# A change to a kernel

A Trainium2 kernel in raw Bass. Each change is traced through the code before it is run; then its result is given, and at the end why.

## The inputs

From the reference program:

~~~python
D_MODEL = 1024
BATCH = 1
SEQ = 512
DEPTH = 2
DEC_BATCH = 8
DEC_SEQ = 16
PAST_LEN = 256
CHUNK = 64
Q_BLOCK = 128
N_EVEN = (DEPTH + 1) // 2
N_ODD = DEPTH // 2
ALPHA = (2 * DEPTH) ** 0.25
BETA = (8 * DEPTH) ** -0.25
EPS = 1e-5
NEG_INF = -1e30
MLA_HEADS = 8
Q_LORA = 256
KV_LORA = 128
MLA_NOPE_DIM = 64
MLA_ROPE_DIM = 32
MLA_QK_DIM = MLA_NOPE_DIM + MLA_ROPE_DIM
MLA_V_DIM = 64
MLA_ROPE_THETA = 10000.0
MLA_W = MLA_HEADS * MLA_V_DIM
DIFF_HEADS = 4
DIFF_HD = 64
DIFF_ROT = DIFF_HD // 4
ROPE_THETA = 500000.0
DIFF_W = DIFF_HEADS * 2 * DIFF_HD
SB_HEADS = 16
SB_HD = 64
SB_W = SB_HEADS * SB_HD
EVEN_SECTIONS = (Q_LORA, KV_LORA, MLA_ROPE_DIM, MLA_W, DIFF_W, DIFF_W, DIFF_W, DIFF_W)
EVEN_IN = Q_LORA + KV_LORA + MLA_ROPE_DIM + MLA_W + 4 * DIFF_W
EVEN_OUT = MLA_W + DIFF_W
DV_START = Q_LORA + KV_LORA + MLA_ROPE_DIM + MLA_W + 2 * DIFF_W
kernel_name = 'hybrid_stream_mla_diff_stickbreak_step'
~~~

The reference program's inputs, by name, type and shape:

~~~text
x_prompt: float32 [1, 512, 1024]
x_sample: float32 [8, 16, 1024]
cache_mla_ckv: float32 [1, 8, 256, 128]
cache_mla_krope: float32 [1, 8, 256, 32]
cache_diff_k: float32 [1, 8, 256, 4, 2, 64]
cache_diff_v: float32 [1, 8, 256, 4, 128]
cache_sb_k: float32 [1, 8, 256, 16, 64]
cache_sb_v: float32 [1, 8, 256, 16, 64]
w_in_even: float32 [1, 1024, 2976]
q_norm_g: float32 [1, 256]
w_uq: float32 [1, 256, 768]
kv_norm_g: float32 [1, 128]
w_uk: float32 [1, 128, 8, 64]
w_uv: float32 [1, 128, 8, 64]
diff_lambda_q: float32 [1, 2, 64]
diff_lambda_k: float32 [1, 2, 64]
diff_subln_g: float32 [1, 128]
w_out_even: float32 [1, 1024, 1024]
ln_even_g: float32 [1, 1024]
ln_even_b: float32 [1, 1024]
w_in_odd: float32 [1, 1024, 4096]
w_out_odd: float32 [1, 1024, 1024]
ln_odd_g: float32 [1, 1024]
ln_odd_b: float32 [1, 1024]
~~~

## The kernel

This version passes the check below. Parts that the changes do not touch are left out, as marked.

~~~python
from contextlib import ExitStack
import math
import numpy as np
import concourse.bass as bass
from concourse import mybir
F32 = mybir.dt.float32
BF16 = mybir.dt.bfloat16
ALU = mybir.AluOpType
ACT = mybir.ActivationFunctionType
AX_X = mybir.AxisListType.X
P = 128
D = 1024
KD = D // P
SEQ, STREAMS, NEW, PAST = 512, 8, 16, 256
PT_TILES = SEQ // P
TILES = PT_TILES + 1
S_TILE = PT_TILES
TOK = TILES * P
KEYS = PAST + NEW
CKV_SLOTS = 5
MASKS = 2 * P + NEW
SMALL = 13
ALPHA = 4 ** 0.25
EPS = 1e-5
MH, NOPE, ROT, MV = 8, 64, 32, 64
QK = NOPE + ROT
QL, KVL = 256, 128
SEC_A = QL + KVL + ROT
DH, HD, DROT = 4, 64, 16
MLA_W = MH * MV
DIFF_W = DH * 2 * HD
LAM_INIT = 0.8 - 0.6 * math.exp(-0.3 * 0)
MLA_SCALE = QK ** -0.5
HEAD_SCALE = HD ** -0.5
GROUPS, GH = 4, 4
GW = GH * HD
DIFF_ROWS = DH * NEW
def pipeline(steps, fillers, after=None, ahead=None):
    jobs, done = [], 0
    turns = len(steps) + 3
    for job in (ahead(steps[0]) if ahead else []):
        jobs.append(job)
    for i in range(turns):
        if i < len(steps):
            jobs.append(("score", steps[i]))
            if steps[i][0] == "D":
                jobs.append(("score2", steps[i]))
            if ahead and i + 1 < len(steps):
                jobs += ahead(steps[i + 1])
        if 1 <= i <= len(steps):
            jobs.append(("weigh", steps[i - 1]))
        want = len(fillers) * (i + 1) // turns
        jobs += fillers[done:want]
        done = want
        if 2 <= i < len(steps) + 2:
            jobs.append(("turn", steps[i - 2]))
        if 3 <= i:
            jobs.append(("value", steps[i - 3]))
            jobs += after(steps[i - 3]) if after else []
    return jobs
def make_schedule():
    tiles = range(TILES)
    jobs = [("xT", 0, t, h) for t in tiles for h in range(2)]
    jobs += [("A", t) for t in tiles] + [("rms",)]
    jobs += [("G", t) for t in tiles]
    jobs += [("latT", t) for t in tiles]
    for t in tiles:
        jobs += [("uq", t, 0), ("uq", t, 1), ("uqrope", t)]
        if t:
            jobs += [("qT", t - 1, 0), ("qT", t - 1, 1)]
    jobs += [("kn", h) for h in range(MH)]
    jobs += [("qT", S_TILE, 0), ("qT", S_TILE, 1)]
    jobs += [("vm", t) for t in range(PT_TILES)] + [("wukT", 0), ("wukT", 1)] + [("qa", 0), ("qa", 1)]
    fill = later_projections(tiles)
    steps = [("M", t, h) for t in range(PT_TILES) for h in range(MH)] + [("MS", b) for b in range(STREAMS)]
    jobs += pipeline(steps, fill, ahead=lambda s: [("cacheT",) + s] if s[0] == "MS" else [])
    jobs += [("om",), ("qblocks",)]
    steps = [("D", t, h) for t in range(PT_TILES) for h in range(DH)] + [("DS", b) for b in range(STREAMS)]
    jobs += pipeline(
        steps, [("ogT", t, 0) for t in tiles],
        ahead=lambda s: [("cacheT",) + s + (k,) for k in range(2)] if s[0] == "DS" else [],
        after=lambda s: [("post", s[1]), ("ogT", s[1], 1)] if s[0] == "D" and s[2] == DH - 1 else [])
    jobs += [("od",), ("post", S_TILE), ("ogT", S_TILE, 1)]
    for t in tiles:
        jobs += [("out", 0, t, 0), ("out", 0, t, 1), ("ln", 0, t)]
        if t:
            jobs += [("xT", 1, t - 1, 0), ("xT", 1, t - 1, 1)]
    jobs += [("xT", 1, S_TILE, 0), ("xT", 1, S_TILE, 1)]
    def project(g):
        js = [("kv", g, 0)]
        for t in tiles[1:]:
            js += [("kv", g, t), ("kT", g, t - 1)]
        js += [("q", g, 0), ("kT", g, S_TILE), ("q", g, 1), ("qs", g), ("gblocks", g)]
        return js + [("g", g, t) for t in range(PT_TILES)] + [("gs", g)]
    jobs += project(0)
    for g in range(GROUPS):
        steps = [("B", g, t, h) for t in range(PT_TILES) for h in range(GH)]
        steps += [("BS", g, p) for p in range(STREAMS // 2)]
        jobs += pipeline(
            steps, project(g + 1) if g + 1 < GROUPS else [],
            ahead=lambda s: [("cacheT",) + s + (k,) for k in range(2)] if s[0] == "BS" else [],
            after=lambda s: [("oT", s[1], s[2])] if s[0] == "B" and s[3] == GH - 1 else [])
    for t in tiles:
        jobs += [("out", 1, t, 0), ("out", 1, t, 1), ("ln", 1, t)]
    return jobs
def later_projections(tiles):
    names = [("dq", t) for t in tiles] + [("dk", t) for t in tiles]
    fill = []
    for n, job in enumerate(names):
        fill.append(job)
        if n:
            kind, t = names[n - 1]
            fill.append((kind + "T", t))
    fill += [("dv", 0), ("dkT", S_TILE)]
    return fill + [("dv", t) for t in tiles[1:]] + [("gd", t) for t in tiles]
BANKS = {"proj": 2, "score": 2, "turn": 3, "value": 1}
RING_OF = {}
for _k in ("A", "G", "uq", "kn", "vm", "qa", "dq", "dk", "dv", "gd", "om", "out", "kv", "q", "qs", "g", "gs"):
    RING_OF[_k] = "proj"
for _k in ("xT", "latT", "qT", "wukT", "dqT", "dkT", "cacheT", "turn", "ogT", "od", "kT", "oT"):
    RING_OF[_k] = "turn"
for _k in ("score", "score2"):
    RING_OF[_k] = "score"
RING_OF["value"] = "value"
def assign_banks(schedule):
    uses = {r: 0 for r in BANKS}
    where = {}
    for job in schedule:
        ring = RING_OF.get(job[0])
        if ring:
            n = uses[ring]
            where[job] = (f"{ring}{n % BANKS[ring]}", n // BANKS[ring] + 1)
            uses[ring] = n + 1
    return where
def turn_blocks(step):
    if step[0] in ("M", "D"):
        return [(j * P, P) for j in range(step[1] + 1)]
    if step[0] == "B":
        return [(j * P, P) for j in range(step[2] + 1)]
    return [(0, P), (P, P), (PAST, NEW)]
def width(step):
    a, n = turn_blocks(step)[-1]
    return a + n
def trunk_kernel(nc, a, out):
    schedule = make_schedule()
    where = assign_banks(schedule)
    steps = [j[1] for j in schedule if j[0] == "score"]
# ... lines 148 to 151 left out
    def sem(name):
        return ctx.enter_context(nc.semaphore(name))
    def alloc(stack, name, shape, dt=F32):
        return stack.enter_context(nc.sbuf_tensor(name, [P] + shape, dt))
    with ctx:
        def sb(name, shape, dt=F32):
            return alloc(ctx, name, shape, dt)
        x_sb = sb("x_sb", [TILES, D])
        xT = sb("xT", [KD, TOK])
        w_sb = sb("w_sb", [2, KD, 512])
# ... lines 162 to 181 left out
        dv = alloc(l0, "dv", [TILES, DIFF_W])
        diffT = alloc(l0, "diffT", [2, DH, TOK])
        mlaK = alloc(l0, "mlaK", [MH, SEQ])
        vm = alloc(l0, "vm", [PT_TILES, MLA_W])
        uq = alloc(l0, "uq", [2, MH * QK])
# ... lines 187 to 211 left out
        qa = flat(work8)[:, 0:1024].rearrange("p (b n) -> p b n", b=STREAMS)
# ... lines 213 to 227 left out
        kv = alloc(l1, "kv", [2, TILES, 2 * GW])
# ... lines 229 to 233 left out
        oT = alloc(l1, "oT", [KD, TOK])
        qblk1 = alloc(l1, "qblk1", [2, STREAMS, 2, GH * NEW])
        k_c = alloc(l1, "k_c", [4, 2, GW])
        v_c = alloc(l1, "v_c", [4, 2, GW])
        newv1 = alloc(l1, "newv1", [4, GW])
        k_cT = alloc(l1, "k_cT", [4, 2, PAST])
        soft = alloc(l1, "soft", [2, 512])
        cum = alloc(l1, "cum", [512])
        ones = alloc(l1, "ones", [512])
        gains1 = flat(xT)[:, 0:2 * D].rearrange("p (a b) -> p a b", a=2)
        l1.close()
        bank = {f"{r}{i}": ctx.enter_context(nc.psum_tensor(f"{r}{i}", [P, 512], F32))
                for r in BANKS for i in range(BANKS[r])}
        filled = {b: sem(f"filled_{b}") for b in bank}
        drained = {b: sem(f"drained_{b}") for b in bank}
        consts_in, small_in, x_in, xres_in = sem("consts_in"), sem("small_in"), sem("x_in"), sem("xres_in")
        gains_in, gains1_in = sem("gains_in"), sem("gains1_in")
        w_in = [sem(f"w_in{i}") for i in range(3)]
        ckv_in = [sem(f"ckv_in{i}") for i in range(CKV_SLOTS)]
        kr_in, newckv_in = sem("kr_in"), sem("newckv_in")
        dk_in = [sem(f"dk_in{i}") for i in range(2)]
        dv_in = [sem(f"dv_in{i}") for i in range(2)]
        kc_in = [sem(f"kc_in{i}") for i in range(4)]
        vc_in = [sem(f"vc_in{i}") for i in range(4)]
        rms_done, uq_done, rot_done = sem("rms_done"), sem("uq_done"), sem("rot_done")
        setup_done = sem("setup_done")
        blocks_done = sem("blocks_done")
        max_done, weigh_done = sem("max_done"), sem("weigh_done")
# ... lines 262 to 272 left out
        def ps(job):
            return bank[where[job][0]]
        def wait_filled(eng, job):
            eng.wait_ge(filled[where[job][0]], where[job][1])
        def wait_drained(eng, job):
            eng.wait_ge(drained[where[job][0]], where[job][1])
        def wait_bank(eng, job):
            b, n = where[job]
            if n > 1:
                eng.wait_ge(drained[b], n - 1)
        def tok(t):
            return slice(t * P, (t + 1) * P)
        def new(b):
            return slice(SEQ + b * NEW, SEQ + (b + 1) * NEW)
        def ordinal(kinds, pick=lambda j: True):
            js = [j for j in schedule if j[0] in kinds and pick(j)]
            return {j: i + 1 for i, j in enumerate(js)}
# ... lines 290 to 298 left out
        stick_no = {s: i + 1 for i, s in enumerate(sb_steps)}
        def wcols(w, c0, n):
            return w.rearrange("(k p) c -> p k c", p=P)[:, :, c0:c0 + n]
        w0 = a["w_in_even"].rearrange("a k c -> (a k) c")
# ... lines 303 to 320 left out
        ckv_s = out[8].rearrange("a b q c -> (a b q) c")
        kr_s = out[9].rearrange("a b q c -> (a b q) c")
        dk_s = out[10].rearrange("a b q n i d -> (a b q) (n i d)")
        dv_s = out[11].rearrange("a b q n d -> (a b q) (n d)")
        sk_s = out[12].rearrange("a b q n d -> (a b q) (n d)")
        sv_s = out[13].rearrange("a b q n d -> (a b q) (n d)")
        block = ctx.enter_context(nc.Block())
        @block.sync
        def _(sp):
            C_Q, C_G0 = SEC_A + MLA_W, SEC_A
            for t in range(TILES):
                src = x_p[:, t, :] if t < PT_TILES else x_s
                sp.dma_start(x_sb[:, t, :], src).then_inc(x_in, 16)
                if t == 0:
                    sp.dma_start(ident[:, :], a["c_ident"]).then_inc(consts_in, 16)
            sp.dma_start(w_sb[:, 0, :, 0:SEC_A], wcols(w0, 0, SEC_A)).then_inc(w_in[0], 16)
            sp.dma_start(w_sb[:, 1, :, :], wcols(w0, C_G0, MLA_W)).then_inc(w_in[1], 16)
            sp.dma_start(probs[:, 0, 0:MASKS], a["c_masks"]).then_inc(small_in, 16)
            for buf, name in ((sel, "c_sel"), (sign, "c_sign")):
                sp.dma_start(buf[:, :], a[name]).then_inc(small_in, 16)
            sp.dma_start(ropem[:, :, :], a["c_ropem"]).then_inc(small_in, 16)
            sp.dma_start(roped[:, :, :], a["c_roped"]).then_inc(small_in, 16)
            for buf, src in ((g_q, a["q_norm_g"]), (g_kv, a["kv_norm_g"]), (g_sub, a["diff_subln_g"])):
                sp.dma_start(buf[:, :], src.rearrange("a c -> (a c)").partition_broadcast(P)).then_inc(small_in, 16)
            sp.dma_start(lam4[:, 0:2, :], a["diff_lambda_q"].rearrange("a i d -> (a i) d").partition_broadcast(P)).then_inc(small_in, 16)
            sp.dma_start(lam4[:, 2:4, :], a["diff_lambda_k"].rearrange("a i d -> (a i) d").partition_broadcast(P)).then_inc(small_in, 16)
            sp.dma_start(w_uq[:, :, :], a["w_uq"].rearrange("a (k p) c -> p (a k) c", p=P)).then_inc(small_in, 16)
            sp.dma_start(w_uk[:, :], a["w_uk"].rearrange("a c h n -> (a c) (h n)")).then_inc(small_in, 16)
            sp.dma_start(w_uv[:, :], a["w_uv"].rearrange("a c h n -> (a c) (h n)")).then_inc(small_in, 16)
            sp.dma_start(kr_c[:, 2 * ROT:].rearrange("p (b r) -> p b r", r=ROT), kr_cache).then_inc(kr_in, 16)
            for b in range(CKV_SLOTS):
                sp.dma_start(ckv_c[:, b, :, :], ckv_cache[:, b, :, :]).then_inc(ckv_in[b], 16)
            def load_diff_k(b):
                sp.dma_start(dk_c[:, b % 2, :, :], dk_cache[:, b, :, :]).then_inc(dk_in[b % 2], 16)
            def load_diff_v(b):
                sp.dma_start(dv_c[:, b % 2, :, :], dv_cache[:, b, :, :]).then_inc(dv_in[b % 2], 16)
                if b == 0:
                    sp.wait_ge(stored_dv, 16)
                sp.dma_start(newv[0:NEW, b % 2, :], dv_s[b * NEW:(b + 1) * NEW, :]).then_inc(dv_in[b % 2], 16)
            def load_stick_k(g, b):
                sp.dma_start(k_c[:, b % 4, :, :], sk_cache[:, b, :, g * GW:(g + 1) * GW]).then_inc(kc_in[b % 4], 16)
            def load_stick_v(g, b):
                sp.dma_start(v_c[:, b % 4, :, :], sv_cache[:, b, :, g * GW:(g + 1) * GW]).then_inc(vc_in[b % 4], 16)
                if b == 0:
                    sp.wait_ge(stored_v[g], 16)
                sp.dma_start(newv1[0:NEW, b % 4, :],
                             sv_s[b * NEW:(b + 1) * NEW, g * GW:(g + 1) * GW]).then_inc(vc_in[b % 4], 16)
# ... lines 368 to 371 left out
            for job in schedule:
                kind = job[0]
                if job in w_next:
                    slot, w, c0 = w_next[job]
                    wait_filled(sp, job)
                    sp.dma_start(w_sb[:, slot, :, :], wcols(w, c0, 512)).then_inc(w_in[slot], 16)
                if kind == "latT" and job[1] == S_TILE:
                    sp.wait_ge(stored_ckv, 16 * 2)
                    sp.dma_start(newckv[0:NEW, :, :], out[8].rearrange("a b q c -> q (a b) c")).then_inc(newckv_in, 16)
                if kind == "value" and job[1][0] == "MS":
                    b = job[1][1]
                    wait_filled(sp, job)
                    if b + CKV_SLOTS < STREAMS:
                        sp.dma_start(ckv_c[:, b, :, :], ckv_cache[:, b + CKV_SLOTS, :, :]).then_inc(ckv_in[b], 16)
                if job == last_m:
                    for t in range(TILES):
                        src = x_p[:, t, :] if t < PT_TILES else x_s
                        sp.dma_start(x_sb[:, t, :], src).then_inc(xres_in, 16)
                    for b in range(2):
                        load_diff_k(b)
                        load_diff_v(b)
                if job == ("om",):
                    wait_filled(sp, job)
                    for i, name in enumerate(("ln_even_g", "ln_even_b")):
                        sp.dma_start(gains[:, i, :], a[name].rearrange("a c -> (a c)").partition_broadcast(P)).then_inc(gains_in, 16)
                if kind == "cacheT" and job[1] == "DS" and job[3] == 1 and job[2] + 2 < STREAMS:
                    wait_filled(sp, job)
                    load_diff_k(job[2] + 2)
                if kind == "value" and job[1][0] == "DS" and job[1][1] + 2 < STREAMS:
                    wait_filled(sp, job)
                    load_diff_v(job[1][1] + 2)
                if job == ("out", 0, S_TILE, 1):
                    wait_filled(sp, job)
                    sp.dma_start(w_sb[:, 1, :, 0:GW], wcols(w1, D, GW)).then_inc(w_in[1], 16)
                    sp.dma_start(w_sb[:, 1, :, GW:], wcols(w1, 2 * D, GW)).then_inc(w_in[1], 16)
                    sp.dma_start(w_sb[:, 0, :, 0:GW], wcols(w1, 0, GW)).then_inc(w_in[0], 16)
                    sp.dma_start(w_sb[:, 0, :, GW:], wcols(w1, 3 * D, GW)).then_inc(w_in[2], 16)
                if job == ("xT", 1, S_TILE, 1):
                    wait_drained(sp, job)
# ... lines 411 to 415 left out
                if kind == "kv" and job[2] == S_TILE:
                    wait_filled(sp, job)
                    g = job[1] + 1
                    if g < GROUPS:
                        sp.dma_start(w_sb[:, 1, :, 0:GW], wcols(w1, D + g * GW, GW)).then_inc(w_in[1], 16)
                        sp.dma_start(w_sb[:, 1, :, GW:], wcols(w1, 2 * D + g * GW, GW)).then_inc(w_in[1], 16)
                    else:
                        sp.dma_start(w_sb[:, 1, :, :], wcols(wo[1], 512, 512)).then_inc(w_in[1], 16)
                if kind == "qs" and job[1] + 1 < GROUPS:
                    wait_filled(sp, job)
                    sp.dma_start(w_sb[:, 0, :, 0:GW], wcols(w1, (job[1] + 1) * GW, GW)).then_inc(w_in[0], 16)
                if kind == "gs":
                    wait_filled(sp, job)
                    g = job[1] + 1
                    if g < GROUPS:
                        sp.dma_start(w_sb[:, 0, :, GW:], wcols(w1, 3 * D + g * GW, GW)).then_inc(w_in[2], 16)
                    else:
                        sp.dma_start(w_sb[:, 0, :, :], wcols(wo[1], 0, 512)).then_inc(w_in[0], 16)
                        for i, name in enumerate(("ln_odd_g", "ln_odd_b")):
                            sp.dma_start(gains1[:, i, :], a[name].rearrange("a c -> (a c)").partition_broadcast(P)).then_inc(gains1_in, 16)
# ... lines 436 to 449 left out
        def _(pool):
            nc.gpsimd.memset(minus_half[:, :], -0.5).then_inc(pool_step, 1)
            pool.wait_ge(pool_step, 1)
            total = 0
            for job in schedule:
                kind = job[0]
                if kind == "rms":
                    pool.wait_ge(pow_in, pow_no[job])
                    nc.gpsimd.tensor_tensor(ss[:, 2, :], ss[:, 1, :], minus_half[:, :], ALU.pow).then_inc(pow_out, 1)
                    pool.wait_ge(rms_done, 1)
                    pool.dma_start(ckv_s, lat[:, S_TILE, QL:QL + KVL]).then_inc(stored_ckv, 16)
                    pool.dma_start(kr_s, lat[:, S_TILE, QL + KVL:]).then_inc(stored_ckv, 16)
                    pool.wait_ge(stored_ckv, 32)
                    pool.dma_start(ckv_p, lat[:, 0:PT_TILES, QL:QL + KVL]).then_inc(stored_ckv, 16)
                    pool.dma_start(kr_p, lat[:, 0:PT_TILES, QL + KVL:]).then_inc(stored_ckv, 16)
                elif kind == "dk":
                    t = job[1]
                    pool.wait_ge(rot_done, rot_no[job])
                    pool.dma_start(dk_p[t] if t < PT_TILES else dk_s,
                                   rot[:, (rot_no[job] - 1) % 2, :]).then_inc(stored_rot[(rot_no[job] - 1) % 2], 16)
                elif kind == "dv":
                    t = job[1]
                    wait_drained(pool, job)
                    if t < PT_TILES:
                        total += 16
                        pool.dma_start(dv_p[t], dv[:, t, :]).then_inc(stored, 16)
                    else:
                        pool.dma_start(dv_s, dv[:, t, :]).then_inc(stored_dv, 16)
                elif kind == "post":
                    pool.wait_ge(pow_in, pow_no[job])
                    nc.gpsimd.tensor_tensor(ss[:, 2, 0:DH], ss[:, 1, 0:DH], minus_half[:, 0:DH], ALU.pow).then_inc(pow_out, 1)
                elif kind == "ln":
                    pool.wait_ge(pow_in, pow_no[job])
                    nc.gpsimd.tensor_tensor(rstd[:, :], mv[:, 1:2], minus_half[:, 0:1], ALU.pow).then_inc(pow_out, 1)
                    if job[1] == 1:
                        t = job[2]
                        pool.wait_ge(ln_done, ln_no[job])
                        total += 16
                        pool.dma_start(y_p[t] if t < PT_TILES else y_s, x_sb[:, t, :]).then_inc(stored, 16)
                elif kind == "kv":
                    _, g, t = job
                    wait_drained(pool, job)
                    cols = slice(g * GW, (g + 1) * GW)
                    dk_, dv_ = (sk_p[t], sv_p[t]) if t < PT_TILES else (sk_s, sv_s)
                    pool.dma_start(dk_[:, cols], kv[:, g % 2, t, 0:GW]).then_inc(stored_kv[g % 2], 16)
                    pool.dma_start(dv_[:, cols], kv[:, g % 2, t, GW:]).then_inc(
                        stored_kv[g % 2] if t < PT_TILES else stored_v[g], 16)
            pool.wait_ge(stored, total)
            pool.wait_ge(stored_ckv, 64)
            pool.wait_ge(stored_dv, 16)
            for g in range(GROUPS):
                pool.wait_ge(stored_v[g], 16)
            for i in range(2):
                pool.wait_ge(stored_kv[i], 16 * (2 * TILES - 1) * GROUPS // 2)
            pool.wait_ge(stored_rot[0], 16 * 2)
            pool.wait_ge(stored_rot[1], 16 * 3)
        @block.tensor
        def _(pe):
            def mm(o, l, r, first, last):
                return nc.tensor.matmul(o, l, r, start=first, stop=last)
            def project(job, slot, c0, n, t, src=xT):
                wait_bank(pe, job)
                for k in range(KD):
                    i = mm(ps(job)[:, 0:n], src[:, k, tok(t)], w_sb[:, slot, k, c0:c0 + n], k == 0, k == KD - 1)
                i.then_inc(filled[where[job][0]], 1)
            def transposes(job, pieces):
                wait_bank(pe, job)
                for c0, src in pieces:
                    r, c = src.shape
                    i = nc.tensor.transpose(ps(job)[0:c, c0:c0 + r], src, ident[0:r, 0:r])
                i.then_inc(filled[where[job][0]], 1)
            pe.wait_ge(consts_in, 16)
            for job in schedule:
                kind = job[0]
                done = filled[where[job][0]] if job in where else None
                if kind == "xT":
                    _, layer, t, h = job
                    if layer == 0:
                        pe.wait_ge(x_in, 16 * TILES)
                    else:
                        pe.wait_ge(ln_done, ln_no[("ln", 0, t)])
                    transposes(job, [(i * P, x_sb[:, t, (4 * h + i) * P:(4 * h + i + 1) * P]) for i in range(4)])
                elif kind == "A":
                    if job[1] == 0:
                        pe.wait_ge(w_in[0], 16)
                    for h in range(2):
                        wait_drained(pe, ("xT", 0, job[1], h))
                    project(job, 0, 0, SEC_A, job[1])
                elif kind in ("G", "dq", "dk", "dv", "gd"):
                    slot, n = {"G": (1, 1), "dq": (0, 2), "dk": (1, 2), "dv": (0, 3), "gd": (1, 3)}[kind]
                    pe.wait_ge(w_in[slot], 16 * n)
                    project(job, slot, 0, 512, job[1])
                elif kind == "latT":
# ... lines 543 to 546 left out
                elif kind == "uq":
                    _, t, h = job
                    wait_drained(pe, ("latT", t))
                    pe.wait_ge(small_in, 16 * SMALL)
                    wait_bank(pe, job)
                    n = MH * QK // 2
# ... lines 553 to 565 left out
                elif kind == "vm":
                    wait_bank(pe, job)
                    mm(ps(job)[:, :], latT[:, 2, tok(job[1])], w_uv[:, :], True, True).then_inc(done, 1)
                elif kind == "wukT":
                    transposes(job, [(i * P, w_uk[:, (4 * job[1] + i) * NOPE:(4 * job[1] + i + 1) * NOPE]) for i in range(4)])
                elif kind == "qa":
                    wait_drained(pe, ("wukT", job[1]))
                    wait_drained(pe, ("qT", S_TILE, job[1]))
                    wait_bank(pe, job)
                    for i in range(4):
# ... lines 576 to 603 left out
                elif kind in ("score", "score2"):
# ... lines 605 to 608 left out
                    if s[0] == "M":
                        _, t, h = s
                        for j in range(4):
                            wait_drained(pe, ("kn", h))
                            wait_drained(pe, ("latT", j))
                        for i in range(2):
# ... lines 615 to 617 left out
                    elif s[0] == "MS":
                        b = s[1]
                        wait_drained(pe, ("cacheT",) + s)
                        for i in range(2):
                            wait_drained(pe, ("qa", i))
                        qn, qrb = qa[:, b, :], qr[NOPE:QK, b, :]
                        mm(o[:, 0:PAST], qn, ckv_cT[:, b % 2, :], True, False)
# ... lines 625 to 635 left out
                    elif s[0] == "DS":
                        b = s[1]
                        for i in range(2):
                            wait_drained(pe, ("cacheT",) + s + (i,))
                        wait_drained(pe, ("dkT", S_TILE))
                        pe.wait_ge(blocks_done, blocks_no[("qblocks",)])
                        for h in range(DH):
# ... lines 643 to 654 left out
                    else:
                        _, g, pair = s
                        wait_drained(pe, ("kT", g, S_TILE))
                        pe.wait_ge(blocks_done, blocks_no[("gblocks", g)])
                        for i in range(2):
# ... lines 660 to 685 left out
                elif kind == "value":
# ... lines 687 to 692 left out
                    if s[0] == "M":
                        h = s[2]
                        for j in range(last + 1):
                            wait_drained(pe, ("vm", j))
                            m = mm(o[:, 0:MV], w[:, tok(j)], vm[:, j, h * MV:(h + 1) * MV], j == 0, j == last)
                    elif s[0] == "MS":
# ... lines 699 to 703 left out
                    elif s[0] == "D":
                        h = s[2]
                        for j in range(last + 1):
                            wait_drained(pe, ("dv", j))
                            m = mm(o[:, 0:P], w[:, tok(j)], dv[:, j, h * P:(h + 1) * P], j == 0, j == last)
                    elif s[0] == "DS":
# ... lines 710 to 734 left out
                elif kind == "om":
                    wait_drained(pe, ("value", ("MS", STREAMS - 1)))
                    wait_bank(pe, job)
                    for h in range(MH):
                        m = mm(ps(job)[:, h * MV:(h + 1) * MV], o_mlaT[:, h, :], w_uv[:, h * MV:(h + 1) * MV], True, True)
                    m.then_inc(done, 1)
                elif kind == "od":
                    wait_drained(pe, ("value", ("DS", STREAMS - 1)))
                    transposes(job, [(h * P, od_T[:, h, :]) for h in range(DH)])
                elif kind == "ogT":
                    _, t, h = job
                    if h == 0:
                        wait_drained(pe, ("value", ("M", t, MH - 1)) if t < PT_TILES else ("om",))
                    else:
                        pe.wait_ge(post_done, post_no[("post", t)])
                    transposes(job, [(i * P, gates[:, t, (4 * h + i) * P:(4 * h + i + 1) * P]) for i in range(4)])
                elif kind == "out":
                    _, layer, t, h = job
                    if layer == 0:
                        for i in range(2):
                            wait_drained(pe, ("ogT", t, i))
                        pe.wait_ge(w_in[h], 16 * 4)
                    else:
                        if t < PT_TILES:
                            for g in range(GROUPS):
                                wait_drained(pe, ("oT", g, t))
                        else:
                            wait_drained(pe, ("value", ("BS", GROUPS - 1, STREAMS // 2 - 1)))
                        pe.wait_ge(w_in[h], 16 * (5 + GROUPS) if h == 0 else 16 * (5 + 2 * GROUPS))
                    project(job, h, 0, 512, t, xT if layer == 0 else oT)
                elif kind == "kv":
                    _, g, t = job
                    pe.wait_ge(w_in[1], 16 * (6 + 2 * g))
                    for h in range(2):
                        wait_drained(pe, ("xT", 1, t, h))
                    project(job, 1, 0, 2 * GW, t)
                elif kind == "kT":
                    _, g, t = job
                    wait_drained(pe, ("kv", g, t))
                    transposes(job, [(i * P, kv[:, g % 2, t, i * P:(i + 1) * P]) for i in range(2)])
                elif kind in ("q", "qs", "gs"):
                    g = job[1]
# ... lines 777 to 794 left out
                elif kind == "oT":
                    _, g, t = job
                    wait_drained(pe, ("value", ("B", g, t, GH - 1)))
                    transposes(job, [(i * P, g1[:, g % 2, t, i * P:(i + 1) * P]) for i in range(2)])
        @block.scalar
        def _(act):
            steps_done = [0]
            def link(ins):
                steps_done[0] += 1
                ins.then_inc(act_step, 1)
                act.wait_ge(act_step, steps_done[0])
            for job in schedule:
                kind = job[0]
                done = drained[where[job][0]] if job in where else None
                if kind == "xT" and job[3] == 1:
                    wait_filled(act, job)
                    nc.scalar.copy(xT[:, 4:8, tok(job[2])], ps(job)[:, :].rearrange("p (k n) -> p k n", k=4)).then_inc(done, 1)
                elif kind == "A":
                    wait_filled(act, job)
                    nc.scalar.copy(lat[:, job[1], :], ps(job)[:, 0:SEC_A]).then_inc(done, 1)
                elif kind in ("G", "gd"):
                    wait_filled(act, job)
                    c0 = MLA_W * (kind == "gd")
                    nc.scalar.activation(gates[:, job[1], c0:c0 + 512], ps(job)[:, :], ACT.Silu).then_inc(done, 1)
                elif kind == "uq":
                    _, t, h = job
                    wait_filled(act, job)
                    n = MH * QK // 2
                    nc.scalar.copy(uq[:, t % 2, h * n:(h + 1) * n], ps(job)[:, 0:n]).then_inc(done, 1)
                elif kind == "qT":
                    _, t, h = job
# ... lines 826 to 828 left out
                elif kind == "vm":
                    wait_filled(act, job)
                    nc.scalar.copy(vm[:, job[1], :], ps(job)[:, :]).then_inc(done, 1)
                elif kind == "qa":
                    wait_filled(act, job)
# ... lines 834 to 848 left out
                elif kind == "dv":
                    wait_filled(act, job)
                    nc.scalar.copy(dv[:, job[1], :], ps(job)[:, :]).then_inc(done, 1)
                elif kind == "cacheT" and job[1] == "DS" or kind == "cacheT" and job[1] == "BS" and job[4] == 0:
                    wait_filled(act, job)
                    src = ps(job)[:, :].rearrange("p (k n) -> p k n", k=4)
                    if job[1] == "DS":
                        nc.scalar.copy(dk_cT[:, job[2] % 2, :, tok(job[3])], src).then_inc(done, 1)
                    else:
                        nc.scalar.copy(k_cT[:, (2 * job[3]) % 4, :, :].rearrange("p a b -> p (a b)"), ps(job)[:, :]).then_inc(done, 1)
# ... lines 859 to 924 left out
        def _(dve):
            v = nc.vector
            steps_done = [0]
            def link(ins):
                steps_done[0] += 1
                ins.then_inc(dve_step, 1)
                dve.wait_ge(dve_step, steps_done[0])
            def rotate(x1, x2, cos, sin, t1, t2):
                v.tensor_tensor(t1, x1, sin, ALU.mult)
                link(v.tensor_tensor(t2, x2, sin, ALU.mult))
                v.tensor_tensor(x1, x1, cos, ALU.mult)
                link(v.tensor_tensor(x2, x2, cos, ALU.mult))
                link(v.tensor_tensor(x1, x1, t2, ALU.subtract))
                return v.tensor_tensor(x2, x2, t1, ALU.add)
            v.memset(kr_c[:, 0:2 * ROT], 0.0).then_inc(setup_done, 1)
            for job in schedule:
# ... lines 941 to 1050 left out
                elif kind == "weigh" and job[1] in weigh_no:
# ... lines 1052 to 1060 left out
                    elif s[0] == "D":
# ... lines 1062 to 1064 left out
                        v.scalar_tensor_tensor(out=p, in0=p, scalar=coef[:, 0, r:r + 1], in1=p2,
                                               op0=ALU.mult, op1=ALU.add).then_inc(weigh_done, 1)
                    else:
                        v.tensor_scalar(csel[:, s[1] % 2, :], sel[:, :], coef[:, 0, r:r + 1], sign[:, 0:1],
# ... lines 1069 to 1110 left out
                elif kind == "qblocks":
                    wait_drained(dve, ("dqT", S_TILE))
                    link(v.memset(qblk[:, :, :, :], 0.0))
                    for h in range(DH):
# ... lines 1115 to 1119 left out
                elif kind == "post":
                    t = job[1]
                    o = rot[:, t % 2, :]
                    if t < PT_TILES:
                        wait_drained(dve, ("value", ("D", t, DH - 1)))
                    else:
                        wait_drained(dve, ("od",))
                    o3 = o.rearrange("p (h c) -> p h c", h=DH)
                    s3 = sq2.rearrange("p (h c) -> p h c", h=DH)
                    link(v.tensor_tensor(sq2, o, o, ALU.mult))
                    link(v.tensor_reduce(ss[:, 0, 0:DH], s3, AX_X, ALU.add))
                    v.tensor_scalar(ss[:, 1, 0:DH], ss[:, 0, 0:DH], 1.0 / (2 * HD), EPS, ALU.mult, ALU.add).then_inc(pow_in, 1)
                    g_ = gates[:, t, MLA_W:].rearrange("p (h c) -> p h c", h=DH)
                    wait_drained(dve, ("gd", t))
                    link(v.tensor_tensor(g_, g_, g_sub[:, :].unsqueeze(1).broadcast_to([P, DH, 2 * HD]), ALU.mult))
                    dve.wait_ge(pow_out, pow_no[job])
                    link(v.tensor_tensor(o3, o3, ss[:, 2, 0:DH].unsqueeze(2).broadcast_to([P, DH, 2 * HD]), ALU.mult))
                    v.tensor_tensor(g_, g_, o3, ALU.mult).then_inc(post_done, 1)
                elif kind == "out":
                    _, layer, t, h = job
                    wait_filled(dve, job)
                    if layer == 0:
                        dve.wait_ge(xres_in, 16 * TILES)
                    x_ = x_sb[:, t, h * 512:(h + 1) * 512]
                    v.scalar_tensor_tensor(out=x_, in0=x_, scalar=ALPHA, in1=ps(job)[:, :], op0=ALU.mult,
                                           op1=ALU.add).then_inc(done, 1)
                elif kind == "ln":
                    _, layer, t = job
                    gg = gains if layer == 0 else gains1
                    x_ = x_sb[:, t, :]
                    dve.wait_ge(gains_in if layer == 0 else gains1_in, 32)
                    for h in range(2):
                        wait_drained(dve, ("out", layer, t, h))
                    v.bn_stats(bn[:, 0, :], x_[:, 0:512])
                    link(v.bn_stats(bn[:, 1, :], x_[:, 512:]))
                    link(v.bn_aggr(mv[:, :], bn[:, :, :]))
                    v.tensor_scalar(mv[:, 1:2], mv[:, 1:2], EPS, None, ALU.add).then_inc(pow_in, 1)
                    dve.wait_ge(pow_out, pow_no[job])
                    link(v.tensor_scalar(x_, x_, mv[:, 0:1], rstd[:, 0:1], ALU.subtract, ALU.mult))
                    link(v.tensor_tensor(x_, x_, gg[:, 0, :], ALU.mult))
                    v.tensor_tensor(x_, x_, gg[:, 1, :], ALU.add).then_inc(ln_done, 1)
                elif kind == "kT":
                    _, g, t = job
# ... lines 1163 to 1165 left out
                    wait_filled(dve, job)
                    v.tensor_copy(kT[:, g % 2, :, tok(t)], ps(job)[:, 0:2 * P].rearrange("p (k n) -> p k n", k=2)).then_inc(done, 1)
                elif kind == "gblocks":
                    g = job[1]
                    wait_drained(dve, ("qs", g))
                    for h in range(GH):
                        r = slice(HD * (h % 2), HD * (h % 2) + HD)
# ... lines 1173 to 1183 left out
                elif kind == "oT":
                    _, g, t = job
                    wait_filled(dve, job)
                    v.tensor_copy(oT[:, 2 * g:2 * g + 2, tok(t)], ps(job)[:, 0:2 * P].rearrange("p (k n) -> p k n", k=2)).then_inc(done, 1)
_INS = ['x_prompt', 'x_sample', 'cache_mla_ckv', 'cache_mla_krope', 'cache_diff_k', 'cache_diff_v', 'cache_sb_k',
        'cache_sb_v', 'w_in_even', 'q_norm_g', 'w_uq', 'kv_norm_g', 'w_uk', 'w_uv', 'diff_lambda_q',
        'diff_lambda_k', 'diff_subln_g', 'w_out_even', 'ln_even_g', 'ln_even_b', 'w_in_odd', 'w_out_odd',
        'ln_odd_g', 'ln_odd_b']
_OUTS = [(1, SEQ, D), (STREAMS, NEW, D), (1, 1, SEQ, KVL), (1, 1, SEQ, ROT), (1, 1, SEQ, DH, 2, HD),
# ... lines 1193 to 1206 left out
    def rope(rot, theta):
        half = rot // 2
        inv = np.exp(np.float32(-math.log(theta)) * np.arange(half, dtype=np.float32) * np.float32(2.0 / rot))
        ang = pos[:, None] * inv[None, :].astype(np.float32)
        both = np.concatenate([np.cos(ang), np.sin(ang)], 1).astype(np.float32)
        return np.ascontiguousarray(both.reshape(TILES, P, rot).transpose(1, 0, 2))
    return {"c_ident": np.eye(P, dtype=np.float32), "c_masks": masks, "c_sel": sel, "c_sign": sign,
            "c_ropem": rope(ROT, 10000.0), "c_roped": rope(DROT, 500000.0)}
def kernel(**inputs):
# ... lines 1216 to 1219 left out
    for name, x in list((n, inputs[n]) for n in _INS) + list(shape_constants().items()):
        x = np.ascontiguousarray(x)
        arrays[f"in_{name}_dram"] = x
        aps[name] = nc.dram_tensor(f"in_{name}_dram", x.shape, mybir.dt.from_np(x.dtype), kind="ExternalInput").ap()
    outs = [nc.dram_tensor(f"out_{i}_dram", shape, F32, kind="ExternalOutput").ap() for i, shape in enumerate(_OUTS)]
# ... lines 1225 to 1228 left out
~~~

## The check

Each version is built for the chip and then run in the instruction-level simulator with its race detector on. The run must end, and the outputs must be finite and agree with the reference within bounds. A version can fail by a data race, a semaphore race, a deadlock, NaN or inf, wrong values, a read of memory that it has not written, or a refusal by the build. The simulator fills memory that was never written with NaN and refuses most reads of bytes that still belong to an earlier tile.

## Change 1, to the kernel above

~~~diff
--- before.py
+++ after.py
@@ -36,7 +36,7 @@
 GW = GH * HD
 DIFF_ROWS = DH * NEW
 def pipeline(steps, fillers, after=None, ahead=None):
-    jobs, done = [], 0
+    jobs, done, later = [], 0, {}
     turns = len(steps) + 3
     for job in (ahead(steps[0]) if ahead else []):
         jobs.append(job)
@@ -52,12 +52,19 @@
         want = len(fillers) * (i + 1) // turns
         jobs += fillers[done:want]
         done = want
+        jobs += later.pop(i, [])
         if 2 <= i < len(steps) + 2:
             jobs.append(("turn", steps[i - 2]))
         if 3 <= i:
             jobs.append(("value", steps[i - 3]))
-            jobs += after(steps[i - 3]) if after else []
+            for turns_on, job in (after(steps[i - 3]) if after else []):
+                later.setdefault(i + turns_on, []).append(job)
+    for i in sorted(later):
+        jobs += later[i]
     return jobs
+def mingle(prompt, samples):
+    n = len(prompt) // len(samples)
+    return [s for i, one in enumerate(samples) for s in prompt[i * n:(i + 1) * n] + [one]]
 def make_schedule():
     tiles = range(TILES)
     jobs = [("xT", 0, t, h) for t in tiles for h in range(2)]
@@ -72,18 +79,23 @@
     jobs += [("qT", S_TILE, 0), ("qT", S_TILE, 1)]
     jobs += [("vm", t) for t in range(PT_TILES)] + [("wukT", 0), ("wukT", 1)] + [("qa", 0), ("qa", 1)]
     fill = later_projections(tiles)
-    steps = [("M", t, h) for t in range(PT_TILES) for h in range(MH)] + [("MS", b) for b in range(STREAMS)]
+    steps = mingle([("M", t, h) for t in range(PT_TILES) for h in range(MH)], [("MS", b) for b in range(STREAMS)])
     jobs += pipeline(steps, fill, ahead=lambda s: [("cacheT",) + s] if s[0] == "MS" else [])
     jobs += [("om",), ("qblocks",)]
-    steps = [("D", t, h) for t in range(PT_TILES) for h in range(DH)] + [("DS", b) for b in range(STREAMS)]
+    fill = [("ogT", t, 0) for t in range(2)]
+    for t in tiles:
+        fill += [("outp", 0, t, 0), ("outp", 0, t, 1)] + ([("ogT", t + 2, 0)] if t + 2 < TILES else [])
+    steps = mingle([("D", t, h) for t in range(PT_TILES) for h in range(DH)], [("DS", b) for b in range(STREAMS)])
     jobs += pipeline(
-        steps, [("ogT", t, 0) for t in tiles],
+        steps, fill,
         ahead=lambda s: [("cacheT",) + s + (k,) for k in range(2)] if s[0] == "DS" else [],
-        after=lambda s: [("post", s[1]), ("ogT", s[1], 1)] if s[0] == "D" and s[2] == DH - 1 else [])
-    jobs += [("od",), ("post", S_TILE), ("ogT", S_TILE, 1)]
+        after=lambda s: [(0, ("post", s[1])), (2, ("ogT", s[1], 1))] if s[0] == "D" and s[2] == DH - 1 else [])
+    jobs += [("od",), ("post", S_TILE)]
     for t in tiles:
         jobs += [("out", 0, t, 0), ("out", 0, t, 1), ("ln", 0, t)]
-        if t:
+        if t == 0:
+            jobs += [("ogT", S_TILE, 1)]
+        else:
             jobs += [("xT", 1, t - 1, 0), ("xT", 1, t - 1, 1)]
     jobs += [("xT", 1, S_TILE, 0), ("xT", 1, S_TILE, 1)]
     def project(g):
@@ -94,12 +106,13 @@
         return js + [("g", g, t) for t in range(PT_TILES)] + [("gs", g)]
     jobs += project(0)
     for g in range(GROUPS):
-        steps = [("B", g, t, h) for t in range(PT_TILES) for h in range(GH)]
-        steps += [("BS", g, p) for p in range(STREAMS // 2)]
+        steps = mingle([("B", g, t, h) for t in range(PT_TILES) for h in range(GH)],
+                       [("BS", g, p) for p in range(STREAMS // 2)])
+        fill = project(g + 1) if g + 1 < GROUPS else [("outp", 1, t, h) for t in tiles for h in range(2)]
         jobs += pipeline(
-            steps, project(g + 1) if g + 1 < GROUPS else [],
+            steps, fill,
             ahead=lambda s: [("cacheT",) + s + (k,) for k in range(2)] if s[0] == "BS" else [],
-            after=lambda s: [("oT", s[1], s[2])] if s[0] == "B" and s[3] == GH - 1 else [])
+            after=lambda s: [(1, ("oT", s[1], s[2]))] if s[0] == "B" and s[3] == GH - 1 else [])
     for t in tiles:
         jobs += [("out", 1, t, 0), ("out", 1, t, 1), ("ln", 1, t)]
     return jobs
@@ -115,7 +128,7 @@
     return fill + [("dv", t) for t in tiles[1:]] + [("gd", t) for t in tiles]
 BANKS = {"proj": 2, "score": 2, "turn": 3, "value": 1}
 RING_OF = {}
-for _k in ("A", "G", "uq", "kn", "vm", "qa", "dq", "dk", "dv", "gd", "om", "out", "kv", "q", "qs", "g", "gs"):
+for _k in ("A", "G", "uq", "kn", "vm", "qa", "dq", "dk", "dv", "gd", "om", "out", "outp", "kv", "q", "qs", "g", "gs"):
     RING_OF[_k] = "proj"
 for _k in ("xT", "latT", "qT", "wukT", "dqT", "dkT", "cacheT", "turn", "ogT", "od", "kT", "oT"):
     RING_OF[_k] = "turn"
@@ -246,7 +259,8 @@
                 for r in BANKS for i in range(BANKS[r])}
         filled = {b: sem(f"filled_{b}") for b in bank}
         drained = {b: sem(f"drained_{b}") for b in bank}
-        consts_in, small_in, x_in, xres_in = sem("consts_in"), sem("small_in"), sem("x_in"), sem("xres_in")
+        consts_in, small_in, xres_in = sem("consts_in"), sem("small_in"), sem("xres_in")
+        x_in = [sem(f"x_in{t}") for t in range(TILES)]
         gains_in, gains1_in = sem("gains_in"), sem("gains1_in")
         w_in = [sem(f"w_in{i}") for i in range(3)]
         ckv_in = [sem(f"ckv_in{i}") for i in range(CKV_SLOTS)]
@@ -330,7 +344,7 @@
             C_Q, C_G0 = SEC_A + MLA_W, SEC_A
             for t in range(TILES):
                 src = x_p[:, t, :] if t < PT_TILES else x_s
-                sp.dma_start(x_sb[:, t, :], src).then_inc(x_in, 16)
+                sp.dma_start(x_sb[:, t, :], src).then_inc(x_in[t], 16)
                 if t == 0:
                     sp.dma_start(ident[:, :], a["c_ident"]).then_inc(consts_in, 16)
             sp.dma_start(w_sb[:, 0, :, 0:SEC_A], wcols(w0, 0, SEC_A)).then_inc(w_in[0], 16)
@@ -384,12 +398,12 @@
                     if b + CKV_SLOTS < STREAMS:
                         sp.dma_start(ckv_c[:, b, :, :], ckv_cache[:, b + CKV_SLOTS, :, :]).then_inc(ckv_in[b], 16)
                 if job == last_m:
+                    for b in range(2):
+                        load_diff_k(b)
+                        load_diff_v(b)
                     for t in range(TILES):
                         src = x_p[:, t, :] if t < PT_TILES else x_s
                         sp.dma_start(x_sb[:, t, :], src).then_inc(xres_in, 16)
-                    for b in range(2):
-                        load_diff_k(b)
-                        load_diff_v(b)
                 if job == ("om",):
                     wait_filled(sp, job)
                     for i, name in enumerate(("ln_even_g", "ln_even_b")):
@@ -507,10 +521,10 @@
         def _(pe):
             def mm(o, l, r, first, last):
                 return nc.tensor.matmul(o, l, r, start=first, stop=last)
-            def project(job, slot, c0, n, t, src=xT):
+            def project(job, slot, c0, n, t, src=xT, ks=range(KD)):
                 wait_bank(pe, job)
-                for k in range(KD):
-                    i = mm(ps(job)[:, 0:n], src[:, k, tok(t)], w_sb[:, slot, k, c0:c0 + n], k == 0, k == KD - 1)
+                for k in ks:
+                    i = mm(ps(job)[:, 0:n], src[:, k, tok(t)], w_sb[:, slot, k, c0:c0 + n], k == ks[0], k == ks[-1])
                 i.then_inc(filled[where[job][0]], 1)
             def transposes(job, pieces):
                 wait_bank(pe, job)
@@ -525,7 +539,7 @@
                 if kind == "xT":
                     _, layer, t, h = job
                     if layer == 0:
-                        pe.wait_ge(x_in, 16 * TILES)
+                        pe.wait_ge(x_in[t], 16)
                     else:
                         pe.wait_ge(ln_done, ln_no[("ln", 0, t)])
                     transposes(job, [(i * P, x_sb[:, t, (4 * h + i) * P:(4 * h + i + 1) * P]) for i in range(4)])
@@ -748,20 +762,18 @@
                     else:
                         pe.wait_ge(post_done, post_no[("post", t)])
                     transposes(job, [(i * P, gates[:, t, (4 * h + i) * P:(4 * h + i + 1) * P]) for i in range(4)])
-                elif kind == "out":
+                elif kind in ("outp", "out"):
                     _, layer, t, h = job
+                    early = 4 if layer == 0 else 2 * (GROUPS - 1)
+                    ks = range(early) if kind == "outp" else range(early, KD)
                     if layer == 0:
-                        for i in range(2):
-                            wait_drained(pe, ("ogT", t, i))
+                        wait_drained(pe, ("ogT", t, int(kind == "out")))
                         pe.wait_ge(w_in[h], 16 * 4)
                     else:
-                        if t < PT_TILES:
-                            for g in range(GROUPS):
-                                wait_drained(pe, ("oT", g, t))
-                        else:
-                            wait_drained(pe, ("value", ("BS", GROUPS - 1, STREAMS // 2 - 1)))
+                        for g in range(GROUPS - 1) if kind == "outp" else [GROUPS - 1]:
+                            wait_drained(pe, ("oT", g, t) if t < PT_TILES else ("value", ("BS", g, STREAMS // 2 - 1)))
                         pe.wait_ge(w_in[h], 16 * (5 + GROUPS) if h == 0 else 16 * (5 + 2 * GROUPS))
-                    project(job, h, 0, 512, t, xT if layer == 0 else oT)
+                    project(job, h, 0, 512, t, xT if layer == 0 else oT, ks)
                 elif kind == "kv":
                     _, g, t = job
                     pe.wait_ge(w_in[1], 16 * (6 + 2 * g))
@@ -1135,14 +1147,19 @@
                     dve.wait_ge(pow_out, pow_no[job])
                     link(v.tensor_tensor(o3, o3, ss[:, 2, 0:DH].unsqueeze(2).broadcast_to([P, DH, 2 * HD]), ALU.mult))
                     v.tensor_tensor(g_, g_, o3, ALU.mult).then_inc(post_done, 1)
-                elif kind == "out":
+                elif kind in ("outp", "out"):
                     _, layer, t, h = job
-                    wait_filled(dve, job)
-                    if layer == 0:
-                        dve.wait_ge(xres_in, 16 * TILES)
                     x_ = x_sb[:, t, h * 512:(h + 1) * 512]
-                    v.scalar_tensor_tensor(out=x_, in0=x_, scalar=ALPHA, in1=ps(job)[:, :], op0=ALU.mult,
-                                           op1=ALU.add).then_inc(done, 1)
+                    if kind == "outp":
+                        if layer == 0:
+                            dve.wait_ge(xres_in, 16 * TILES)
+                        wait_filled(dve, job)
+                        v.scalar_tensor_tensor(out=x_, in0=x_, scalar=ALPHA, in1=ps(job)[:, :], op0=ALU.mult,
+                                               op1=ALU.add).then_inc(done, 1)
+                    else:
+                        wait_drained(dve, ("outp", layer, t, h))
+                        wait_filled(dve, job)
+                        v.tensor_tensor(x_, x_, ps(job)[:, :], ALU.add).then_inc(done, 1)
                 elif kind == "ln":
                     _, layer, t = job
                     gg = gains if layer == 0 else gains1
~~~

### Trace

1. The diff, hunk by hunk.
 - `pipeline`: adds a dict `later`, a `later.pop(i, [])` before the turn and value jobs, an insertion of `after` jobs under key `i + turns_on` after the value job, and a flush at the end.
 - `mingle`: interleaves prompt steps with sample steps.
 - `make_schedule`: mingles M/MS, D/DS and B/BS, adds `outp` jobs as fillers, gives `after` delays (0 for post, 2 for ogT, 1 for oT), and moves the last `ogT`.
 - `RING_OF`: `outp` joins the "proj" banks.
 - `x_in` becomes a list of one semaphore per tile, in the DMA and in the `xT` wait.
 - `last_m`: the diff cache loads now precede the residual loads.
 - PE `project` takes `ks`; `outp`/`out` split the contraction.
 - DVE `outp`/`out`: first half does ALPHA*x plus PSUM, second half adds PSUM.

2. x_in. Each tile's DMA does `then_inc(x_in[t], 16)` and PE does `pe.wait_ge(x_in[t], 16)`. `transposes` reads only `x_sb[:, t, ...]`. The Trainium skill's DMA page says the full 16 means all data has landed, and there is one DMA per semaphore. This closes, and is tighter than the shared count.

3. mingle sizes. M/MS: n = 32 // 8 = 4, so MS 0 is step 4, M(3,7) is step 38 and MS 7 is step 39. D/DS: n = 16 // 8 = 2. B/BS: n = 16 // 4 = 4. Every division is exact, so no prompt step is lost.

4. Does interleaving MS starve its inputs? `("qa", 0)`, `("qa", 1)` and the `latT` jobs stand before the pipeline, and `cacheT` for MS 0 is emitted at turn 3 by `ahead`. The sync queue reloads `ckv_c` after `wait_filled` of the value job for b = 0, 1, 2, in schedule order. The lines for `cacheT`, the `turn` buffers and the slot counters are left out, so their reuse guards cannot be followed. The definition of `last_m` is also left out. No printed line fails here.

5. Can sync hang at `sp.wait_ge(stored_dv, 16)`? In `later_projections` the list has 19 + 2 + 4 + 5 = 30 entries and `("dv", 4)` is at index 24. With 43 turns, by turn 41 the count is 30 * 42 // 43 = 29, so that job is already in the schedule before the value job of step 38 or 39. Moving the diff loads ahead of the residual loads does not make this wait depend on them.

6. `later` is traced now. Within a turn the order is: score, weigh, fillers, `jobs += later.pop(i, [])`, turn job, value job, and then `later.setdefault(i + turns_on, []).append(job)`. With `turns_on` = 1 the key i+1 is popped on the next turn. With `turns_on` = 2 the key i+2 is popped two turns later. With `turns_on` = 0 the key is i, and the pop of key i has already run in this turn. Is key i popped anywhere else in the loop? The next turn pops i+1. The only other reader is `for i in sorted(later): jobs += later[i]` after the loop. A delay of 0 therefore means "at the end of the pipeline".

7. Which jobs use delay 0? Only `(0, ("post", s[1]))`, in the D pipeline, beside `(2, ("ogT", s[1], 1))`. Positions with n = 2: step 0 D(0,0), 1 D(0,1), 2 DS 0, 3 D(0,2), 4 D(0,3), 5 DS 1, 6 D(1,0), 7 D(1,1), 8 DS 2, 9 D(1,2), 10 D(1,3). There are 24 steps, so `turns` = 27 and i runs 0 to 26.
 - Value of D(0,3), step 4, is emitted at i = 7. `later[7] = [post 0]`, `later[9] = [ogT(0,1)]`.
 - At i = 9, `later.pop(9)` emits `ogT(0,1)`; `post 0` has not been emitted.
 - Middle: D(1,3) is step 10, value at i = 13, `later[13] = [post 1]`, and `ogT(1,1)` comes out at i = 15.
 - Last: D(3,3) is step 22, value at i = 25, `later[25] = [post 3]`, `later[27] = [ogT(3,1)]`; 27 is outside the loop.
 - The flush emits post 0, post 1, post 2, post 3, ogT(3,1). So three of the ogT jobs stand ahead of their own post.

8. Does the order matter on the engines? On PE, `ogT` with h = 1 runs `pe.wait_ge(post_done, post_no[("post", t)])`. For t = 0 the first post has ordinal 1 if `post_no` follows `ordinal` over the schedule; that definition is left out, but it must be at least 1. `post_done` is raised only by the DVE line `v.tensor_tensor(g_, g_, o3, ALU.mult).then_inc(post_done, 1)`, inside the DVE `post` branch. PE walks the schedule in order, so it stands at `ogT(0,1)` in turn 9 and issues nothing after it.

9. Can DVE reach `post 0` meanwhile? DVE also walks the schedule in order and `post 0` comes after turn 26. The fillers are `[ogT(0,0), ogT(1,0), outp(0,0,0), outp(0,0,1), ogT(2,0), outp(0,1,0), ...]`, 2 + 10 + 3 = 15 in all. By turn 9 the count is 15 * 10 // 27 = 5; by turn 10 it is 15 * 11 // 27 = 6, which emits `outp(0,1,0)`. DVE there runs `wait_filled(dve, job)`, and the increment belongs to PE's `project` for that same job, which sits behind the blocked `ogT(0,1)`. The `filled` counts are per bank and rise one use at a time, so no other increment meets it. The cycle is PE waiting on DVE `post 0`, and DVE waiting on PE `outp(0,1,0)`. It rests on printed lines alone.

10. Would PE get as far as `ogT(0,1)`? Before it are `outp(0,0,0)` and `(0,0,1)`, which need `w_in[h]` at 64 and `("ogT", 0, 0)` drained. The last old projections, `gd`, end the first pipeline, and the `w_next` table with the fourth loads is left out, though the unchanged `out` wait used the same value 64. On DVE, `outp` needs `xres_in` at 80, fed by five loads at `last_m`. Neither depends on a post.

11. Remaining places, briefly. The contraction split for layer 0 is k 0–3 then 4–7, and for layer 1 it is 0–5 then 6–7; `start` and `stop` use `ks[0]` and `ks[-1]`, so each group begins cleanly in its own bank use. The PSUM page's `first_mm` rule is satisfied. DVE `out` waits for `outp` drained before adding in place. The delay of 1 for oT is popped or flushed properly. Late posts would also read `rot[:, t % 2, :]` after D(2,·) values reuse the slot, unless the left-out value drain guards it, but execution stops before that.

12. Weighing: the post/ogT inversion is certain on every schedule, and stops the run in turn 9 of the D pipeline. The unseen slot guards under interleaving are only possible faults. The forecast is a deadlock, with PE on `post_done` and DVE on `filled` of the proj bank.

Verdict before the run: it deadlocks (chance of passing: 3 in 100).

### Result

The version deadlocked.

~~~text
DeadlockException: Deadlock detected!
simulate(): machine quiescent with 19 timeline(s) still parked — deadlock:
  core 0 I-132: parked on SemWait { wait: SyncWait { sync_type: semaphore, id: 106, ant_name: Some("filled_turn2"), wait_mode: sem_ge_imm, wait_value: Some(35), wait_reg: None }, receive_overhead_ns: 0 }
  core 0 I-2388: parked on SemWait { wait: SyncWait { sync_type: semaphore, id: 162, ant_name: Some("post_done"), wait_mode: sem_ge_imm, wait_value: Some(1), wait_reg: None }, receive_overhead_ns: 12 }
  core 0 I-371: parked on SemWait { wait: SyncWait { sync_type: semaphore, id: 160, ant_name: Some("pow_in"), wait_mode: sem_ge_imm, wait_value: Some(2), wait_reg: None }, receive_overhead_ns: 35 }
  core 0 I-6141: parked on SemWait { wait: SyncWait { sync_type: semaphore, id: 106, ant_name: Some("filled_turn2"), wait_mode: sem_ge_imm, wait_value: Some(34), wait_reg: None }, receive_overhead_ns: 8 }
[cut]
~~~

## Trying a fix

Steps 6 to 9 found this fault. I-2388, parked on `post_done` at 1, fits their PE wait at `ogT(0,1)`. I-371, parked on `pow_in` at 2, fits the pool's wait for post 0. Both `filled_turn2` waits (34, 35) name a turn bank, not the forecast proj bank.

~~~diff
--- before.py
+++ after.py
@@ -60,4 +60,5 @@
             for turns_on, job in (after(steps[i - 3]) if after else []):
                 later.setdefault(i + turns_on, []).append(job)
+            jobs += later.pop(i, [])
     for i in sorted(later):
         jobs += later[i]
~~~

A second pop, after the value job, emits each delay-0 `post` in its own turn, so post 0 comes out in turn 7 and `ogT(0,1)` in turn 9. Delays 1 and 2 keep their places. No job is lost or doubled, because pop removes the key. The left-out slot counters and buffer guards, under steps now mingled, may still hide a race. That risk is real but smaller than the certainty of the old cycle. Chance of passing: 72 in 100.

The patched version passed the check.

The run confirms that emitting `post` in the turn under which it is filed ends the deadlock; it was in the simulator, not on a chip. The patch cures the fault. It adds no wait and gives up nothing of the change: `ogT` still comes two turns after the value. The race that the forecast feared in left-out guards did not show, but the mingled steps and the split projections passed only together, so no hunk is proven alone.

## Why change 1 failed

The deciding rule comes from the code: each engine walks one schedule in order, so a wait must not stand in a job ahead of the job that raises it, if the raising engine needs later work of the waiting one to get there. Before the change, `post` and then `ogT` were appended straight after the value, and that protected them. A chip would hang too (not run): the Trainium skill's page on debugging hangs names unsatisfiable semaphore waits as a cause.

The trace in hindsight. Steps 6 to 8 decided it: the key popped before it is filed, `ogT(0,1)` in turn 9, PE on `post_done`. Recounted, the numbers of steps 7 and 9 hold (24 steps, 27 turns, 15 fillers, 5 then 6 emitted).

The place of DVE in steps 9 and 12, on `filled` of the proj bank, is not confirmed: the printed part of the message shows no proj bank, and DVE may stop before `outp(0,1,0)`. DVE lines there are left out. The cycle needs only that DVE meets a wait on later PE work before `post 0`, as it does at `outp(0,1,0)` at the latest.

Step 4 rested on left-out lines; the patched version shows that the interleaving runs. Step 11's late `rot` reads rest on the left-out value drain; the patched version emits `post 0` in turn 7, before any D(2,·) value.

To carry over. When a schedule builder defers jobs by a turn count, check whether the pop for a turn runs before or after jobs are filed under it, and run the smallest delay by hand. Then check that no job waits ahead of the job that raises its semaphore where the raising engine needs later work of the waiting one to get there.
